# GLA level exponents and state exponents on the Vector engine issued one head ahead, with the head loop's last trip peeled off

A Trainium2 kernel in raw Bass, reviewed for correctness before it was run.

## The reference

~~~python
import math
import jax, jax.numpy as jnp
from jax import lax
import numpy as np
D_MODEL = 2048
BATCH = 1
SEQ = 256
DEPTH = 1
GRID_W = 64
CTX_LEN = 256
RET_HEADS = 4
RET_DK = 256
RET_DV = 256
GLA_HEADS = 4
GLA_DK = 128
GLA_DV = 256
GLA_LOW_RANK = 16
GLA_GATE_NORM = 16.0
CHUNK = 64
D_FF = ((8 * D_MODEL // 3 + 255) // 256) * 256
ROPE_BASE = 10000.0
EPS = 1e-6
RET_QK = RET_HEADS * RET_DK
RET_VW = RET_HEADS * RET_DV
GLA_KW = GLA_HEADS * GLA_DK
GLA_VW = GLA_HEADS * GLA_DV
SPLIT_SIZES = (RET_QK, RET_VW, GLA_KW, GLA_VW, 2 * GLA_LOW_RANK,
               RET_QK, RET_VW, GLA_KW, GLA_VW, D_MODEL, D_MODEL)
N_CTX_COLS = RET_QK + RET_VW + GLA_KW + GLA_VW + 2 * GLA_LOW_RANK
D_IN = sum(SPLIT_SIZES)
kernel_name = 'hybrid_retention_gla_block'
def rms_norm(t, w):
    tf = t.astype(jnp.float32)
    return tf * lax.rsqrt(jnp.mean(tf * tf, axis=-1, keepdims=True) + EPS) * w
def split_cols(p, sizes):
    offsets = []
    acc = 0
    for s in sizes[:-1]:
        acc += s
        offsets.append(acc)
    return jnp.split(p, offsets, axis=-1)
def to_heads(t, n_heads):
    b, l, _ = t.shape
    return t.reshape(b, l, n_heads, -1).transpose(0, 2, 1, 3).astype(jnp.float32)
def merge_heads(t):
    b, h, l, d = t.shape
    return t.transpose(0, 2, 1, 3).reshape(b, l, h * d)
def axial_rope_tables(pos_r, pos_c, dk):
    n_f = dk // 4
    inv = ROPE_BASE ** (-jnp.arange(n_f, dtype=jnp.float32) / n_f)
    ang = jnp.concatenate([pos_r[:, None] * inv, pos_c[:, None] * inv], axis=-1)
    return jnp.cos(ang), jnp.sin(ang)
def apply_rope(t, cos, sin):
    half = t.shape[-1] // 2
    t1, t2 = t[..., :half], t[..., half:]
    return jnp.concatenate([t1 * cos - t2 * sin, t1 * sin + t2 * cos], axis=-1)
def head_layer_norm(o):
    mu = jnp.mean(o, axis=-1, keepdims=True)
    var = jnp.mean(jnp.square(o - mu), axis=-1, keepdims=True)
    return (o - mu) * lax.rsqrt(var + EPS)
def head_rms_norm(o):
    return o * lax.rsqrt(jnp.mean(o * o, axis=-1, keepdims=True) + EPS)
def ctx_final_state(k, v, log_a):
    b = jnp.cumsum(log_a, axis=2)
    w = jnp.exp(b[:, :, -1:, :] - b)
    return jnp.einsum('bhjd,bhjv->bhdv', k * w, v)
def chunk_recurrence(q, k, v, log_a, s0, exclusive):
    bsz, nh, length, _ = q.shape
    dv = v.shape[-1]
    n_chunks = length // CHUNK
    scalar = log_a.shape[-1] == 1
    mask = jnp.tril(jnp.ones((CHUNK, CHUNK), dtype=bool), k=-1 if exclusive else 0)
    def chunks(t):
        return jnp.moveaxis(t.reshape(bsz, nh, n_chunks, CHUNK, t.shape[-1]), 2, 0)
    def step(s, inp):
        qc, kc, vc, ac = inp
        b = jnp.cumsum(ac, axis=2)
        b_last = b[:, :, -1:, :]
        diff = b[:, :, :, None, :] - b[:, :, None, :, :]
        decay = jnp.exp(jnp.where(mask[:, :, None], diff, -jnp.inf))
        if scalar:
            scores = jnp.einsum('bhid,bhjd->bhij', qc, kc) * decay[..., 0]
        else:
            scores = jnp.einsum('bhid,bhjd,bhijd->bhij', qc, kc, decay)
        o = (jnp.einsum('bhij,bhjv->bhiv', scores, vc)
             + jnp.einsum('bhid,bhdv->bhiv', qc * jnp.exp(b), s))
        s_new = (jnp.exp(b_last[:, :, 0, :, None]) * s
                 + jnp.einsum('bhjd,bhjv->bhdv', kc * jnp.exp(b_last - b), vc))
        return s_new, o
    _, o = lax.scan(step, s0, (chunks(q), chunks(k), chunks(v), chunks(log_a)))
    return jnp.moveaxis(o, 0, 2).reshape(bsz, nh, length, dv)
def bidirectional_recurrence(q, k, v, la_f, la_b, kc, vc, lac_f, lac_b):
    flip = lambda t: jnp.flip(t, axis=2)
    s_f = ctx_final_state(kc, vc, lac_f)
    s_b = ctx_final_state(flip(kc), flip(vc), flip(lac_b))
    o_f = chunk_recurrence(q, k, v, la_f, s_f, False)
    o_b = flip(chunk_recurrence(flip(q), flip(k), flip(v), flip(la_b), s_b, True))
    return o_f + o_b
def hybrid_mixer(h, hc, w_in, ret_decay, gla_a_up, gla_a_bias, ret_gn, gla_gn,
                 w_up_ret, w_up_gla, w_out, cos, sin):
    f32 = jnp.float32
    bsz, length, _ = h.shape
    lc = hc.shape[1]
    p = h @ w_in
    pc = hc @ w_in[:, :N_CTX_COLS]
    rk, rv, gk, gv, ga, rq, rg, gq, gg, gate_a, gate_b = split_cols(p, SPLIT_SIZES)
    rkc, rvc, gkc, gvc, gac = split_cols(pc, SPLIT_SIZES[:5])
    log_gamma = -jnp.exp(ret_decay.astype(f32))
    def ret_la(n, d):
        return jnp.broadcast_to(log_gamma[d][None, :, None, None], (bsz, RET_HEADS, n, 1))
    q_r = apply_rope(to_heads(rq, RET_HEADS), cos, sin) * (RET_DK ** -0.5)
    k_r = apply_rope(to_heads(rk, RET_HEADS), cos, sin)
    o_r = bidirectional_recurrence(q_r, k_r, to_heads(rv, RET_HEADS), ret_la(length, 0), ret_la(length, 1),
                                   to_heads(rkc, RET_HEADS), to_heads(rvc, RET_HEADS),
                                   ret_la(lc, 0), ret_la(lc, 1))
    o_r = merge_heads(head_layer_norm(o_r)) * ret_gn * jax.nn.silu(rg.astype(f32))
    y_ret = o_r @ w_up_ret
    def gla_la(a_low, d):
        z = a_low[..., d * GLA_LOW_RANK:(d + 1) * GLA_LOW_RANK] @ gla_a_up[d] + gla_a_bias[d]
        return to_heads(jax.nn.log_sigmoid(z.astype(f32)) / GLA_GATE_NORM, GLA_HEADS)
    q_g = to_heads(gq, GLA_HEADS) * (GLA_DK ** -0.5)
    o_g = bidirectional_recurrence(q_g, to_heads(gk, GLA_HEADS), to_heads(gv, GLA_HEADS),
                                   gla_la(ga, 0), gla_la(ga, 1),
                                   to_heads(gkc, GLA_HEADS), to_heads(gvc, GLA_HEADS),
                                   gla_la(gac, 0), gla_la(gac, 1))
    o_g = merge_heads(head_rms_norm(o_g)) * gla_gn * jax.nn.silu(gg.astype(f32))
    y_gla = o_g @ w_up_gla
    merged = jax.nn.sigmoid(gate_a.astype(f32)) * y_ret + jax.nn.sigmoid(gate_b.astype(f32)) * y_gla
    return merged @ w_out
def setup_inputs(seed: int = 0) -> dict:
    key = jax.random.key(seed)
    ks = jax.random.split(key, 24)
    f32 = jnp.float32
    def nrm(k, shape, scale):
        return jax.random.normal(k, shape, f32) * scale
    ret_init = np.log(-np.log(1.0 - np.exp(np.linspace(np.log(1.0 / 32), np.log(1.0 / 512), RET_HEADS))))
    ret_decay = jnp.asarray(ret_init, f32)[None, None, :] + nrm(ks[10], (DEPTH, 2, RET_HEADS), 0.05)
    return {
        'x': nrm(ks[0], (BATCH, SEQ, D_MODEL), 1.0),
        'c': nrm(ks[1], (BATCH, D_MODEL), 1.0),
        'ctx': nrm(ks[2], (BATCH, CTX_LEN, D_MODEL), 1.0),
        'c_ctx': nrm(ks[3], (D_MODEL,), 1.0),
        'w_mod': nrm(ks[4], (DEPTH, D_MODEL, 6 * D_MODEL), 0.5 * D_MODEL ** -0.5),
        'b_mod': nrm(ks[5], (DEPTH, 6 * D_MODEL), 0.01),
        'norm_mix_pre': 1.0 + nrm(ks[6], (DEPTH, D_MODEL), 0.05),
        'norm_mix_post': 1.0 + nrm(ks[7], (DEPTH, D_MODEL), 0.05),
        'norm_ffn_pre': 1.0 + nrm(ks[8], (DEPTH, D_MODEL), 0.05),
        'norm_ffn_post': 1.0 + nrm(ks[9], (DEPTH, D_MODEL), 0.05),
        'w_in': nrm(ks[11], (DEPTH, D_MODEL, D_IN), D_MODEL ** -0.5),
        'ret_decay': ret_decay,
        'gla_a_up': nrm(ks[12], (DEPTH, 2, GLA_LOW_RANK, GLA_KW), GLA_LOW_RANK ** -0.5),
        'gla_a_bias': nrm(ks[13], (DEPTH, 2, GLA_KW), 0.01),
        'ret_gn': 1.0 + nrm(ks[14], (DEPTH, RET_VW), 0.05),
        'gla_gn': 1.0 + nrm(ks[15], (DEPTH, GLA_VW), 0.05),
        'w_up_ret': nrm(ks[16], (DEPTH, RET_VW, D_MODEL), RET_VW ** -0.5),
        'w_up_gla': nrm(ks[17], (DEPTH, GLA_VW, D_MODEL), GLA_VW ** -0.5),
        'w_out': nrm(ks[18], (DEPTH, D_MODEL, D_MODEL), D_MODEL ** -0.5),
        'ffn_w_gate': nrm(ks[19], (DEPTH, D_MODEL, D_FF), D_MODEL ** -0.5),
        'ffn_w_up': nrm(ks[20], (DEPTH, D_MODEL, D_FF), D_MODEL ** -0.5),
        'ffn_w_down': nrm(ks[21], (DEPTH, D_FF, D_MODEL), D_FF ** -0.5),
    }
def reference(x, c, ctx, c_ctx, w_mod, b_mod, norm_mix_pre, norm_mix_post, norm_ffn_pre, norm_ffn_post,
              w_in, ret_decay, gla_a_up, gla_a_bias, ret_gn, gla_gn, w_up_ret, w_up_gla, w_out,
              ffn_w_gate, ffn_w_up, ffn_w_down):
    f32 = jnp.float32
    out_dtype = x.dtype
    length = x.shape[1]
    rows = length // GRID_W
    pos_r = jnp.repeat(jnp.arange(rows, dtype=f32), GRID_W)
    pos_c = jnp.tile(jnp.arange(GRID_W, dtype=f32), rows)
    cos, sin = axial_rope_tables(pos_r, pos_c, RET_DK)
    h_state = x.astype(f32)
    for i in range(DEPTH):
        mod = jax.nn.silu(c.astype(f32)) @ w_mod[i] + b_mod[i]
        sh1, sc1, g1, sh2, sc2, g2 = jnp.split(mod, 6, axis=-1)
        mod_c = jax.nn.silu(c_ctx.astype(f32)) @ w_mod[i][:, :2 * D_MODEL] + b_mod[i][:2 * D_MODEL]
        shc, scc = jnp.split(mod_c, 2)
        h = rms_norm(h_state, norm_mix_pre[i]) * (1.0 + sc1[:, None]) + sh1[:, None]
        hc = rms_norm(ctx, norm_mix_pre[i]) * (1.0 + scc) + shc
        y = hybrid_mixer(h, hc, w_in[i], ret_decay[i], gla_a_up[i], gla_a_bias[i], ret_gn[i], gla_gn[i],
                         w_up_ret[i], w_up_gla[i], w_out[i], cos, sin)
        h_state = h_state + g1[:, None] * rms_norm(y, norm_mix_post[i])
        h = rms_norm(h_state, norm_ffn_pre[i]) * (1.0 + sc2[:, None]) + sh2[:, None]
        y = (jax.nn.silu(h @ ffn_w_gate[i]) * (h @ ffn_w_up[i])) @ ffn_w_down[i]
        h_state = h_state + g2[:, None] * rms_norm(y, norm_ffn_post[i])
    return h_state.astype(out_dtype)
_drawn_inputs = setup_inputs
def setup_inputs(seed=0):
    import zlib
    import numpy as np
    out = dict(_drawn_inputs(seed))
    spreads = {}
    factors = {'b_mod': 3.098,
     'norm_mix_post': 3.506,
     'norm_ffn_pre': 2.85,
     'norm_ffn_post': 3.806,
     'gla_a_bias': 8.0,
     'ret_gn': 5.467,
     'gla_gn': 5.275}
    for name, (base, spread) in spreads.items():
        noise = np.random.default_rng([zlib.crc32(name.encode()), seed]).standard_normal(out[name].shape)
        drawn = base * np.exp(spread * noise) if base else spread * noise
        out[name] = __import__('jax').numpy.asarray(drawn.astype(out[name].dtype))
    for name, factor in factors.items():
        out[name] = (out[name] * factor).astype(out[name].dtype)
    return out
~~~

## The kernel before

This version passed the check below.

Parts that the change does not touch are left out, as marked.

~~~python
import math
from contextlib import ExitStack
import numpy as np
import concourse.bass as bass
from concourse import mybir
F32 = mybir.dt.float32
F32R = mybir.dt.float32r
U8 = mybir.dt.uint8
ALU = mybir.AluOpType
ACT = mybir.ActivationFunctionType
AX_X = mybir.AxisListType.X
P = 128
D = 2048
KT = D // P
L = 256
MT = L // P
N = 512
RH, RDK = 4, 256
GH, GDK, GDV = 4, 128, 256
LOW = 16
D_FF = ((8 * D // 3 + 255) // 256) * 256
C_RK, C_RV, C_GK, C_GV, C_GA = 0, 1024, 2048, 2560, 3584
C_RQ, C_RG, C_GQ, C_GG, C_GATE_A = 3616, 4640, 5664, 6176, 7200
D_IN = 11296
EPS = 1e-6
GATE_NORM = 16.0
CTX_BLOCKS = C_GA // N
LAT_BLOCKS = (D_IN - C_RQ) // N
FF_BLOCKS = D_FF // N
OUT_BLOCKS = D // N
RAW, SPLIT = 8, 4
MOD_BLOCKS = 8
QUARTERS = 4
LEVELS = [1, 2, 4, 8, 16, 32, 64, 128]
# ... lines 35 to 56 left out
def build(nc, x, c, ctx_in, c_ctx, w_mod, b_mod, norm_mix_pre, norm_mix_post, norm_ffn_pre, norm_ffn_post,
# ... lines 58 to 60 left out
    px = nc.dram_tensor("px", (L, D_IN), F32, kind="Internal").ap()
    pc = nc.dram_tensor("pc", (L, C_GA), F32, kind="Internal").ap()
    kwd = nc.dram_tensor("kwd", (2, L, GH * GDK), F32, kind="Internal").ap()
    gwd = nc.dram_tensor("gwd", (2, D), F32, kind="Internal").ap()
    accd = nc.dram_tensor("accd", (3, P, D), F32, kind="Internal").ap()
    hsd = nc.dram_tensor("hsd", (L, D), F32, kind="Internal").ap()
    with ExitStack() as ctx:
# ... lines 68 to 76 left out
        def S(name):
            if name not in sems:
                sems[name] = ctx.enter_context(nc.semaphore(name))
# ... lines 80 to 115 left out
        K = 1024
# ... lines 117 to 182 left out
        ps = ctx.enter_context(nc.psum_tensor("ps", [P, 8, N], F32))
# ... lines 184 to 206 left out
        S_CTX = len(opening) - 8
        S_LAT = S_CTX + 8 * CTX_BLOCKS
        S_UP = S_LAT + 8 * LAT_BLOCKS
        S_OUT = S_UP + 8 * OUT_BLOCKS
        S_FFN = S_OUT + 8 * OUT_BLOCKS
        DOWN_SLOTS = D_FF // P // 2
        S_DOWN = S_FFN + 16 * FF_BLOCKS
# ... lines 214 to 217 left out
        CHUNK_AT = [0, 2, 4, 6, 9, 11, 13, 15, 17, 19, 22, 24, 26, 28, 30, 31]
        XR_AT = list(range(5, 13))
# ... lines 220 to 222 left out
        def _(sp):
            def slot(s, j, src, k, col):
# ... lines 225 to 227 left out
                if not isinstance(s, int) or j >= RAW:
                    sp.wait_ge(w_low, s + (j - RAW + 1))
                sp.dma_start(raw[:, q, :, :], src[:, k:k + 2, bass.ds(col, N)]).then_inc(landed[q], 16)
            sp.dma_start(ident[:, :], k_ident).then_inc(S("rows_landed"), 16)
            r0 = 0
# ... lines 233 to 293 left out
        def _(pool):
# ... lines 295 to 358 left out
            def load(dst, src, col, name):
                pool.dma_start(dst, src[:, :, bass.ds(col, dst.shape[2])]).then_inc(S(name), 16)
            def load_g_qk(h):
                load(g_q[:, :, :], px_t, h * GDK + C_GQ, "g_qk_landed")
# ... lines 363 to 378 left out
            def load_g_gate(h):
                load(g_g[:, :, :], px_t, h * GDV + C_GG, "gates_landed")
            def head(i, last):
                pool.wait_ge(S("r_qk_landed"), i * 32 + 32)
                for n, t in enumerate((r_q, r_k)):
# ... lines 384 to 387 left out
                    pool.wait_ge(S("rope_prod"), i * 8 + (4 * n + 4))
                    pool.tensor_tensor(a, r_tmp[:, 0, :, :], r_tmp[:, 1, :, :], ALU.subtract).then_inc(S("rope_ready"), 1)
                    pool.tensor_tensor(b, r_tmp[:, 2, :, :], r_tmp[:, 3, :, :], ALU.add).then_inc(S("rope_ready"), 1)
                    pool.wait_ge(S("rope_ready"), i * 4 + (2 * n + 2))
# ... lines 392 to 436 left out
            head(RH - 1, True)
            pool.wait_ge(S("gla_head_done"), RH + 1)
            pool.wait_ge(S("ret_head_done"), RH + 1)
            pool.wait_ge(stored[2], 16 * 12)
            pool.wait_ge(stored[3], 16 * 12)
# ... lines 442 to 455 left out
            pool.dma_start(hs[:, :, :], x.rearrange("(m p) n -> p m n", p=P)).then_inc(S("res_landed"), 16)
            pool.dma_start(g1w[:, :], gwd[0:1, :].broadcast_to([P, D])).then_inc(S("res_landed"), 16)
            pool.dma_start(acc2[:, :, :], accd.rearrange("g p n -> p g n")).then_inc(S("acc_landed"), 16)
            pool.wait_ge(S("ssy_ready"), 2)
# ... lines 460 to 471 left out
            pool.dma_start(hs2[:, :, :], hsd.rearrange("(m p) n -> p m n", p=P)).then_inc(S("end_landed"), 16)
            pool.dma_start(g2w[:, :], gwd[1:2, :].broadcast_to([P, D])).then_inc(S("end_landed"), 16)
            pool.wait_ge(S("ssy_ready"), 4)
            pool.tensor_tensor(rstd[:, 0:MT], ssq[:, 0:MT], minus_half[:, 0:MT], ALU.pow).then_inc(S("rstd_ready"), 1)
        @block.scalar
        def _(act):
# ... lines 478 to 486 left out
            def stage_ctx(b, group):
                act.wait_ge(w_used, b * 8 + (S_CTX + 8))
                for m in range(4):
                    if not isinstance(b, int) or b > 0:
                        act.wait_ge(stored[m], b * 16)
                    act.activation(stage[:, m, :], bank(4 * group + m), ACT.Copy).then_inc(staged[m], 1)
            def store_ctx(b):
                for m in range(4):
                    act.wait_ge(staged[m], b + 1)
                    act.dma_start((px if m < 2 else pc)[m % 2 * P:(m % 2 + 1) * P, bass.ds(b * N, N)], stage[:, m, :])\
                        .then_inc(stored[m], 16)
            def store_lat(i, t):
                for m in range(2):
                    b = 2 * (t % 2) + m
                    act.wait_ge(staged[b], i + (CTX_BLOCKS + t // 2 + 1))
                    act.dma_start(px[m * P:(m + 1) * P, bass.ds(i * (2 * N) + (C_RQ + t * N), N)], stage[:, b, :])\
                        .then_inc(stored[b], 16)
            def stage_lat(i, t):
# ... lines 505 to 509 left out
            def load_chunk(i, n, g, k):
                if not isinstance(i, int) or n >= 2:
                    act.wait_ge(S("wm_used"), i * 16 + (n - 1))
                act.dma_start(wm[:, n % 2, :], w_mod_k[:, k, bass.ds(i * D + (2 + g) * D, D)])\
                    .then_inc(S(f"wm_landed{n % 2}"), 16)
            act.wait_ge(S("cols_turned"), 1)
# ... lines 516 to 553 left out
            for j in range(8):
# ... lines 555 to 559 left out
                load_chunk(0, j + 1, 0, j + 1)
            with act.Fori(0, 2) as i:
                for u in range(2):
                    for j in range(8):
# ... lines 564 to 579 left out
            def at_pre(p):
# ... lines 581 to 596 left out
                if p in (17, 18):
                    d = p - 17
                    act.wait_ge(S("sums_done"), d + 1)
                    act.activation(cum[:, d, :, :], bank(4, 4).rearrange("p (h n) -> p h n", h=GH)[:, :, 0:L + 1],
                                   ACT.Copy).then_inc(S("cum_ready"), 1)
                if p in (19, 20):
                    d = p - 19
                    act.wait_ge(S("ctx_sums_done"), d + 1)
                    act.activation(kw[:, d, :, :], bank(4 + 2 * d, 2).rearrange("p (m n) -> p m n", m=MT), ACT.Exp,
                                   scale=1.0 / GATE_NORM).then_inc(S("kw_exp"), 1)
# ... lines 607 to 609 left out
                if p in (40, 42, 44, 46):
# ... lines 611 to 615 left out
                    act.activation(dmat[:, h, 0:2, :], dist[:, 2, :, :], ACT.Exp, scale=lg[:, h:h + 1])
                    act.activation(d_ctx[:, h, :, :], dist[:, 3, :, :], ACT.Exp, scale=lg[:, RH + h:RH + h + 1])\
                        .then_inc(S("dctx_exp"), 1)
            for t in range(7):
                for j in range(8):
                    if j == 0 and t == 0:
                        stage_ctx(6, 0)
                    if j == 1 and t == 0:
                        store_ctx(6)
                    if j == 4 and t > 0:
                        stage_lat(0, t - 1)
                    if j == 5 and t > 0:
                        store_lat(0, t - 1)
                    at_pre(8 * t + j)
                    split(S_LAT + 8 * t, j)
                    n = late_chunk(8 * t + j)
                    if n is not None and n + 1 < 4 * KT:
                        load_chunk(0, n + 1, *chunk_of(n + 1))
            with act.Fori(0, RH) as i:
                for p in range(16):
                    if p in (4, 12):
                        stage_lat(i, 6 + (p - 4) // 8)
                    if p in (5, 13):
                        store_lat(i, 6 + (p - 4) // 8)
                    if p == 1:
                        act.wait_ge(S("g_qk_turned"), i + 1)
                        act.activation(g_qkt[:, 0, :], bank(6)[:, 0:L], ACT.Copy, scale=GDK ** -0.5)\
                            .then_inc(S("g_qkt_ready"), 1)
                        act.activation(g_qkt[:, 1, :], bank(6)[:, L:2 * L], ACT.Copy).then_inc(S("g_qkt_ready"), 1)
                        act.wait_ge(S("g_st_arg"), i + 1)
                        act.activation(g_st[:, 1, :], g_st[:, 1, :], ACT.Exp, scale=1.0 / GATE_NORM)\
                            .then_inc(S("g_st_exp"), 1)
                        act.activation(g_st[:, 0:1, :], cum[:, 0, bass.ds(i, 1), 1:L + 1], ACT.Exp, scale=1.0 / GATE_NORM)\
                            .then_inc(S("g_st_exp"), 1)
                    if p in (2, 6):
                        act.wait_ge(S("g_arg_ready"), i * 2 + (1 + p // 4))
                        act.activation(g_arg[:, :, :, :], g_arg[:, :, :, :], ACT.Exp, scale=1.0 / GATE_NORM)\
                            .then_inc(S("g_exp_ready"), 1)
                    if p == 3:
                        act.wait_ge(S("g_state_done"), i + 1)
                        act.activation(g_s[:, :, :], bank(6).rearrange("p (d n) -> p d n", d=2), ACT.Copy)\
                            .then_inc(S("g_s_ready"), 1)
                    if p == 4:
                        act.wait_ge(S("r_kc_turned"), i + 1)
                        act.activation(r_kt[:, 0:2, :], bank(4).rearrange("p (f n) -> p f n", f=2), ACT.Copy)\
                            .then_inc(S("r_kct_ready"), 1)
                    if p == 7:
                        act.wait_ge(S("r_qk_turned"), i + 1)
                        act.activation(r_qt[:, :, :], bank(5).rearrange("p (f n) -> p f n", f=2), ACT.Copy,
                                       scale=RDK ** -0.5).then_inc(S("r_qkt_ready"), 1)
                        act.activation(r_kt[:, 2:4, :], bank(4).rearrange("p (f n) -> p f n", f=2), ACT.Copy)\
                            .then_inc(S("r_qkt_ready"), 1)
                    if p == 9:
                        act.wait_ge(S("g_levels_done"), i * 2 + 2)
                        act.activation(g_a[:, 2:4, :], bank(7)[:, L:2 * L].rearrange("p (a n) -> p a n", a=2), ACT.Copy)\
                            .then_inc(S("g_cross_ready"), 1)
                    if p == 10:
                        act.wait_ge(S("gates_landed"), i * 32 + 32)
                        act.activation(g_g[:, :, :], g_g[:, :, :], ACT.Silu).then_inc(S("g_silu"), 1)
                        act.activation(r_g[:, :, :], r_g[:, :, :], ACT.Silu).then_inc(S("r_silu"), 1)
                    split(i * 16 + (S_LAT + 8 * 7), p)
            for g in range(2):
                act.wait_ge(S("ret_head_done" if g == 0 else "gla_head_done"), RH + 1)
                act.activation(o_hi[:, g, :, :], o_t[:, g, :, :], ACT.Copy).then_inc(S("o_hi_ready"), 1)
            def turn_merged(n):
                act.wait_ge(S("turned"), n + 1)
                act.activation(h_hi[:, bass.ds(n * 4, 4), :], bank(4, 2).rearrange("p (q n) -> p q n", q=4), ACT.Copy)\
                    .then_inc(S("turned_hi"), 1)
            def up_block(s, n, prev):
                for j in range(8):
                    if j == 4 and prev is None:
                        stage_lat(0, 14)
                    if j == 5 and prev is None:
                        store_lat(0, 14)
                    if j == 6 and prev is not None:
                        turn_merged(prev)
                    if j >= 6:
# ... lines 693 to 696 left out
            up_block(S_UP, 0, None)
            with act.Fori(0, OUT_BLOCKS - 1) as i:
                up_block(i * 8 + (S_UP + 8), i + 1, i)
            def square_y(n, jk, slots, first):
                pair = 1 - n % 2
                act.wait_ge(w_used, slots)
                for m in range(MT):
                    if first + n + m > 0:
                        act.wait_ge(S("y_square"), 2 * (first + n) + m)
                    act.activation(jk[:, 0:N], bank(2 * pair + m), ACT.Square, accum_out=ssy[:, m, n:n + 1])\
                        .then_inc(S("y_square"), 1)
# ... lines 708 to 721 left out
            def turn_hidden(n):
                act.wait_ge(S("turned"), n + (OUT_BLOCKS + 1))
                act.activation(hid_hi[:, bass.ds(n * 4, 4), :], bank(4, 2).rearrange("p (q n) -> p q n", q=4), ACT.Copy)\
                    .then_inc(S("turned_hi"), 1)
            def ffn_block(s, n, prev):
                for j in range(16):
                    if prev is None and j < 8:
# ... lines 729 to 736 left out
                        act.activation(h_hi[:, 2 * j:2 * j + 2, :], h2f[:, j % 2, :, :], ACT.Copy).then_inc(S("h2_hi_ready"), 1)
                    if prev is not None and j == 6:
                        turn_hidden(prev)
                    if j == 12:
                        act.wait_ge(w_used, n * 16 + (S_FFN + 8))
                        if prev is not None:
                            act.wait_ge(S("hid_n_ready"), n)
                        act.activation(sg[:, :, :], bank(2, 2).rearrange("p (m n) -> p m n", m=MT), ACT.Silu)\
                            .then_inc(S("silu_ready"), 1)
                    if prev is None and j == 15:
                        act.wait_ge(S("gw_turned"), 2)
                        act.wait_ge(S("gw_stored"), 16)
                        act.activation(gw_rows[:, :], bank(6)[0:KT, 0:P], ACT.Copy).then_inc(S("gw_rows_ready"), 1)
                    if prev is not None or j >= 4:
                        split(s, j)
            ffn_block(S_FFN, 0, None)
            act.wait_ge(S("hs_stored"), 16 * MT)
            with act.Fori(0, FF_BLOCKS - 1) as i:
                ffn_block(i * 16 + (S_FFN + 16), i + 1, i)
            for n in range(OUT_BLOCKS):
# ... lines 757 to 764 left out
        def _(dve):
            def split(s, j):
# ... lines 767 to 769 left out
                dve.tensor_tensor(w_lo[:, j % SPLIT, :, :], raw[:, j % RAW, :, :],
                                  w_hi[:, j % SPLIT, :, :].bitcast(F32), ALU.subtract).then_inc(w_low, 1)
            def add_chunk(i, n, g, k):
                b = n % 2
                a = acc[:, bass.ds(i + g, 1), :].rearrange("p o n -> p (o n)")
                dve.wait_ge(S(f"wm_landed{b}"), i * 128 + 16 * (n // 2 + 1))
                if k == 0:
# ... lines 777 to 784 left out
            dve.tensor_tensor(c4[:, 2:4, :], csil[:, :].rearrange("p (s k) -> p s k", s=2), c4[:, 0:2, :].bitcast(F32),
                              ALU.subtract).then_inc(S("c4_ready"), 1)
            dve.wait_ge(S("square"), 4)
            dve.tensor_scalar(ssq[:, :], ssq[:, :], 1.0 / D, EPS, ALU.mult, ALU.add).then_inc(S("ssq_ready"), 1)
# ... lines 789 to 791 left out
            def modulate(q):
                dve.wait_ge(S("cols_ready"), 3)
                dve.wait_ge(S("mod_cols_done"), 2 * q + 2)
                for a in range(2):
                    k = slice(a * KT + 4 * q, a * KT + 4 * q + 4)
                    dve.tensor_tensor(mod_t[:, k, :], bank(6)[:, 0:64].rearrange("p (k s) -> p k s", s=2)[:, k, :],
                                      cols[:, 80:112].rearrange("p (k o) -> p k o", o=1)[:, k, :].broadcast_to([P, 4, 2]),
                                      ALU.add).then_inc(S("mod_ready"), 1)
                dve.wait_ge(S("mod_ready"), 2 * q + 2)
# ... lines 801 to 823 left out
            for j in range(8):
                add_chunk(0, j, 0, j)
                split(S_CTX + 8, j)
            with dve.Fori(0, 2) as i:
                for u in range(2):
                    for j in range(8):
# ... lines 830 to 832 left out
            for j in range(8):
                add_chunk(0, 40 + j, *chunk_of(40 + j))
                split(S_CTX + 48, j)
            dve.wait_ge(S("ga_hi_ready"), 1)
            dve.tensor_tensor(ga_hl[:, :, 1, :], ga_w[:, :, :], ga_hl[:, :, 0, :].bitcast(F32), ALU.subtract)\
                .then_inc(S("ga_lo_ready"), 1)
            def at_pre(p):
                if p in (8, 14):
                    d = (p - 8) // 6
                    t = la[:, d, :, :].rearrange("p m n -> p (m n)")
                    dve.wait_ge(S("la_step"), 3 * d + 3)
                    dve.scalar_tensor_tensor(out=t, in0=bank(4, 4), scalar=0.0, in1=t, op0=ALU.min, op1=ALU.subtract)\
                        .then_inc(S("la_ready"), 1)
                if p in (20, 21):
                    d = p - 20
                    dve.wait_ge(S("kw_exp"), d + 1)
                    dve.wait_ge(S("gkc_landed"), 16)
                    dve.tensor_tensor(kw[:, d, :, :], kw[:, d, :, :], gkc[:, :, :], ALU.mult).then_inc(S("kw_ready"), 1)
                if p == 39:
                    gate_weight(0, bank(4), 1)
            def gate_weight(d, src, done):
                dve.wait_ge(S("partitions_added"), done)
                dve.tensor_tensor(gw_cols[:, d, :], src[:, 0:KT], cols2[:, 48 * d:48 * d + KT], ALU.add)\
                    .then_inc(S("mod2_part"), 1)
                dve.wait_ge(S("mod2_part"), 1 + 4 * d)
                dve.tensor_tensor(gw_cols[:, d, :], gw_cols[:, d, :], cols2[:, (4 + d) * KT:(5 + d) * KT], ALU.mult)\
                    .then_inc(S("mod2_part"), 1)
            for t in range(7):
                for j in range(8):
                    at_pre(8 * t + j)
                    n = late_chunk(8 * t + j)
                    if n is not None:
                        add_chunk(0, n, *chunk_of(n))
                    split(S_LAT + 8 * t, j)
            def exponents(i, first):
                for e in range(4):
                    h = LEVELS[first + e]
                    n = L // (2 * h)
                    def view(d, a):
                        return cum[:, d, bass.ds(i, 1), a:a + L].rearrange("p o (b u e) -> p (o b) u e", u=2, e=h)
                    def mid(d):
                        return view(d, 0)[:, :, 1, 0:1].broadcast_to([P, n, h])
                    q = g_arg[:, 0, e, :].rearrange("p (b u e) -> p b u e", u=2, e=h)
                    k = g_arg[:, 1, e, :].rearrange("p (b u e) -> p b u e", u=2, e=h)
                    dve.tensor_tensor(q[:, :, 1, :], view(0, 1)[:, :, 1, :], mid(0), ALU.subtract)
                    dve.tensor_tensor(q[:, :, 0, :], mid(1), view(1, 0)[:, :, 0, :], ALU.subtract)
                    dve.tensor_tensor(k[:, :, 0, :], mid(0), view(0, 1)[:, :, 0, :], ALU.subtract)
                    last = dve.tensor_tensor(k[:, :, 1, :], view(1, 0)[:, :, 1, :], mid(1), ALU.subtract)
                last.then_inc(S("g_arg_ready"), 1)
            def hold(n):
                dve.memset(spare[:, n:n + 1], 0.0)
            def weigh(i, r):
                dve.wait_ge(S("g_exp_ready"), i * 2 + (r + 1))
                for a in range(2):
                    last = dve.tensor_tensor(g_arg[:, a, :, :], g_arg[:, a, :, :],
                                             g_qkt[:, a:a + 1, :].broadcast_to([P, 4, L]), ALU.mult)
                last.then_inc(S("g_qk_ready"), 1)
            def pick(i, r, n):
                dve.wait_ge(S("g_levels_done"), i * 2 + (r + 1))
                if r == 1:
                    dve.wait_ge(S("g_cross_ready"), i + 1)
                for e in range(n):
                    if r == 1 or e > 0:
                        dve.wait_ge(S("g_picked"), i * 7 + (4 * r + e))
                    else:
                        dve.wait_ge(S("g_diag_ready"), i + 1)
                    hold(4 * r + e)
                    src = bank(6, 2)[:, e * L:(e + 1) * L].rearrange("p (a n) -> p a n", a=2)
                    dve.copy_predicated(g_a[:, 0:2, :],
                                        mask[:, 4 * r + e:4 * r + e + 1, :].broadcast_to([P, 2, P]), src)\
                        .then_inc(S("g_picked"), 1)
            dve.wait_ge(S("dctx_ready"), RH)
            with dve.Fori(0, RH) as i:
                for p in range(16):
                    if p == 0:
                        exponents(i, 0)
                        dve.tensor_tensor(g_st[:, 1:2, :], cum[:, 1, bass.ds(i, 1), L:L + 1].broadcast_to([P, 1, L]),
                                          cum[:, 1, bass.ds(i, 1), 0:L], ALU.subtract).then_inc(S("g_st_arg"), 1)
                    if p == 3:
                        dve.wait_ge(S("g_qkt_ready"), i * 2 + 2)
                        weigh(i, 0)
                        dve.wait_ge(S("g_st_exp"), i * 2 + 2)
                        dve.tensor_tensor(g_st[:, :, :], g_st[:, :, :], g_qkt[:, 0:1, :].broadcast_to([P, 2, L]), ALU.mult)\
                            .then_inc(S("g_st_ready"), 1)
                        dve.wait_ge(S("g_diag_done"), i + 1)
                        dve.tensor_tensor(g_a[:, 0:2, :], bank(7)[:, 0:L].rearrange("p (a n) -> p a n", a=2),
                                          ident[:, :].rearrange("p (o n) -> p o n", o=1).broadcast_to([P, 2, P]),
                                          ALU.mult).then_inc(S("g_diag_ready"), 1)
                    if p == 5:
                        pick(i, 0, 4)
                        exponents(i, 4)
                    if p == 7:
                        weigh(i, 1)
                    if p == 8:
                        dve.wait_ge(S("r_scores_done"), i + 1)
                        dve.tensor_tensor(r_a[:, :, :], bank(4, 2).rearrange("p (a n) -> p a n", a=4),
                                          dmat[:, bass.ds(i, 1), :, :].rearrange("p o a n -> p (o a) n"), ALU.mult)\
                            .then_inc(S("r_a_ready"), 1)
                    if p == 10:
                        pick(i, 1, 3)
                        dve.wait_ge(S("r_o_done"), i + 1)
                        for m in range(MT):
                            dve.bn_stats(stats[:, 0, m, :], bank(4)[:, m * RDK:(m + 1) * RDK]).then_inc(S("r_stat"), 1)
                        dve.wait_ge(S("r_stat"), i * 4 + 2)
                        hold(8)
                        for m in range(MT):
                            dve.bn_aggr(mv[:, 0, m, :], stats[:, 0, m, :]).then_inc(S("r_stat"), 1)
                        dve.wait_ge(S("r_stat"), i * 4 + 4)
                        dve.tensor_scalar(mv[:, 0, :, 1:2], mv[:, 0, :, 1:2], EPS, None, ALU.add)\
                            .then_inc(S("r_var_ready"), 1)
                    if p == 11:
                        dve.wait_ge(S("g_o_done"), i + 1)
                        for m in range(MT):
                            dve.bn_stats(stats[:, 1, m, :], bank(6)[:, m * GDV:(m + 1) * GDV]).then_inc(S("g_stat"), 1)
                        dve.wait_ge(S("g_stat"), i * 5 + 2)
                        hold(7)
                        for m in range(MT):
                            dve.bn_aggr(mv[:, 1, m, :], stats[:, 1, m, :]).then_inc(S("g_stat"), 1)
# ... lines 951 to 957 left out
                    if p == 12:
                        dve.wait_ge(S("r_silu"), i + 1)
                        for m in range(MT):
                            dve.scalar_tensor_tensor(out=r_g[:, m, :], in0=bank(4)[:, m * RDK:(m + 1) * RDK],
                                                     scalar=mv[:, 0, m, 0:1], in1=r_g[:, m, :],
                                                     op0=ALU.subtract, op1=ALU.mult).then_inc(S("r_centred"), 1)
                        dve.wait_ge(S("r_rstd_ready"), i + 1)
                        dve.wait_ge(S("r_centred"), i * 2 + 2)
                        for m in range(MT):
                            last = dve.tensor_scalar(r_g[:, m, :], r_g[:, m, :], hr[:, 0, m, :], None, ALU.mult)
                        last.then_inc(S("r_on_ready"), 1)
                    if p == 13:
                        dve.wait_ge(S("g_rstd_ready"), i + 1)
                        dve.wait_ge(S("g_silu"), i + 1)
                        for m in range(MT):
                            last = dve.scalar_tensor_tensor(out=g_g[:, m, :], in0=bank(6)[:, m * GDV:(m + 1) * GDV],
                                                            scalar=hr[:, 1, m, :], in1=g_g[:, m, :],
                                                            op0=ALU.mult, op1=ALU.mult)
                        last.then_inc(S("g_on_ready"), 1)
                    if p == 14:
                        dve.wait_ge(S("r_on_turned"), i + 1)
                        dve.tensor_tensor(o_t[:, 0, bass.ds(i * 2, 2), :], bank(5).rearrange("p (a n) -> p a n", a=2),
                                          cols[:, bass.ds(i * 2 + 64, 2)].rearrange("p (a o) -> p a o", o=1)
                                          .broadcast_to([P, 2, L]), ALU.mult).then_inc(S("ret_head_done"), 1)
                    if p == 15:
                        dve.wait_ge(S("g_on_turned"), i + 1)
                        dve.tensor_tensor(o_t[:, 1, bass.ds(i * 2, 2), :], bank(7).rearrange("p (a n) -> p a n", a=2),
                                          cols[:, bass.ds(i * 2 + 72, 2)].rearrange("p (a o) -> p a o", o=1)
                                          .broadcast_to([P, 2, L]), ALU.mult).then_inc(S("gla_head_done"), 1)
                    split(i * 16 + (S_LAT + 8 * 7), p)
            for g in range(2):
                dve.wait_ge(S("o_hi_ready"), g + 1)
                dve.tensor_tensor(o_lo[:, g, :, :], o_t[:, g, :, :], o_hi[:, g, :, :].bitcast(F32), ALU.subtract)\
                    .then_inc(S("o_lo_ready"), 1)
            def merge(j, n):
                if j in (0, 4):
                    g = j // 4
                    dve.wait_ge(w_used, n * 8 + (S_UP + 4 + 4 * g))
                    dve.wait_ge(S(f"gate_ready{g}"), n + 1)
                    dve.tensor_tensor(up_t[:, g, :, :], bank(2 - 2 * g, 2).rearrange("p (m n) -> p m n", m=MT),
                                      gate_s[:, g, :, :], ALU.mult).then_inc(S(f"gate_used{g}"), 1)
                if j == 4:
                    dve.wait_ge(S("gate_used0"), n + 1)
                    dve.wait_ge(S("gate_used1"), n + 1)
                    dve.tensor_tensor(mg[:, :, :], up_t[:, 0, :, :], up_t[:, 1, :, :], ALU.add).then_inc(S("mg_ready"), 1)
                if j == 6:
                    hh = bass.ds(n * 4, 4)
                    dve.wait_ge(S("turned_hi"), n + 1)
                    dve.tensor_tensor(h_lo[:, hh, :], bank(4, 2).rearrange("p (q n) -> p q n", q=4),
                                      h_hi[:, hh, :].bitcast(F32), ALU.subtract).then_inc(S("turned_lo"), 1)
            for j in range(8):
                split(S_UP, j)
            with dve.Fori(0, OUT_BLOCKS - 1) as i:
                for j in range(8):
                    merge(j, i)
                    split(i * 8 + (S_UP + 8), j)
            def scale_y(n, yy, w, first):
                pair = 1 - n % 2
                dve.wait_ge(S("y_square"), 2 * (first + n + 1))
                if first + n == 0:
                    dve.wait_ge(S("res_landed"), 32)
                if first > 0 and n == 0:
                    dve.wait_ge(S("end_landed"), 32)
                dve.tensor_tensor(yy[:, :, n * N:(n + 1) * N], bank(2 * pair, 2).rearrange("p (m n) -> p m n", m=MT),
                                  w[:, n * N:(n + 1) * N].rearrange("p (o n) -> p o n", o=1).broadcast_to([P, MT, N]),
                                  ALU.mult).then_inc(S("y_scaled"), 1)
            for n in range(OUT_BLOCKS):
# ... lines 1025 to 1056 left out
            def hidden(j, n):
# ... lines 1058 to 1062 left out
                if j == 6:
                    hh = bass.ds(n * 4, 4)
                    dve.wait_ge(S("turned_hi"), n + (OUT_BLOCKS + 1))
                    dve.tensor_tensor(hid_lo[:, hh, :], bank(4, 2).rearrange("p (q n) -> p q n", q=4),
                                      hid_hi[:, hh, :].bitcast(F32), ALU.subtract).then_inc(S("turned_lo"), 1)
            for j in range(16):
                if j < 8:
                    dve.wait_ge(S("h2_hi_ready"), j + 1)
                    dve.tensor_tensor(h_lo[:, 2 * j:2 * j + 2, :], h2f[:, j % 2, :, :],
                                      h_hi[:, 2 * j:2 * j + 2, :].bitcast(F32), ALU.subtract).then_inc(S("h2_lo_ready"), 1)
                if j >= 4:
                    split(S_FFN, j)
            with dve.Fori(0, FF_BLOCKS - 1) as i:
                for j in range(16):
                    hidden(j, i)
# ... lines 1078 to 1095 left out
        def _(pe):
            def products(s, j, k, last_k, tiles, first_bank):
# ... lines 1098 to 1101 left out
                for e in range(2):
                    for n, (hi, lo, m) in enumerate(tiles):
                        o = bank(first_bank + n)
                        kk, c = k + e, slice(m * P, (m + 1) * P)
                        pe.matmul(o, hi[:, kk, c], w_hi[:, q, e, :], start=kk == 0, stop=False)
                        pe.matmul(o, hi[:, kk, c], w_lo[:, q, e, :], start=False, stop=False)
                        last = pe.matmul(o, lo[:, kk, c], w_hi[:, q, e, :], start=False, stop=kk == last_k)
                last.then_inc(w_used, 1)
            LAT = [(h_hi, h_lo, 0), (h_hi, h_lo, 1)]
            CTX = LAT + [(hc_hi, hc_lo, 0), (hc_hi, hc_lo, 1)]
# ... lines 1112 to 1116 left out
            def take_mod_columns(n):
# ... lines 1118 to 1122 left out
                for r in range(4):
                    k = (n % 2) * KT + (n // 2) * 4 + r
                    last = pe.matmul(bank(6)[:, 2 * k:2 * k + 2], mod_row[:, n, r * P:(r + 1) * P], take[:, :],
                                     start=True, stop=True)
                last.then_inc(S("mod_cols_done"), 1)
            for s, (kind, n, j) in enumerate(opening):
# ... lines 1129 to 1144 left out
                if s + 5 in XR_AT:
                    if s + 5 == XR_AT[0]:
                        pe.wait_ge(S("diag_ready"), 4)
                    for k in (2 * XR_AT.index(s + 5), 2 * XR_AT.index(s + 5) + 1):
                        if k >= 4:
                            pe.wait_ge(S("xr_ready_odd" if k % 2 else "xr_ready"), (k - 4) // 2 + 1)
                        for m in range(4):
                            last = pe.matmul(bank(k % 4)[:, m * P:(m + 1) * P], xn[:, m, k * P:(k + 1) * P],
                                             diag0[:, m, :], start=True, stop=True)
                        last.then_inc(S("x_turned"), 1)
                if s - 2 in mod_end and s < mod_end[-1]:
# ... lines 1156 to 1178 left out
            def at_pre(p):
# ... lines 1180 to 1198 left out
                if p in (18, 19):
                    d = p - 18
                    pe.wait_ge(S("cum_ready"), 2)
                    for q in range(MT):
                        for m in range(MT):
                            t = (after if d == 0 else before)[:, m, q * P:(q + 1) * P]
                            last = pe.matmul(bank(4 + 2 * d + q), t, la[:, d, 2 + m, :], start=m == 0, stop=m == MT - 1)
                    last.then_inc(S("ctx_sums_done"), 1)
                if p == 37:
                    pe.wait_ge(S("wm_used"), 4 * KT)
                    pe.wait_ge(S("kw_exp"), 2)
                    add_partitions(acc, 0, bank(4), 0)
                if p == 40:
                    turn_gate_weight(0, bank(5))
            def add_partitions(sums, g, dst, first):
                for k in range(KT):
                    last = pe.matmul(dst[:, first + k:first + k + 1], sums[:, g, k * P:(k + 1) * P], ones[:, :],
# ... lines 1216 to 1415 left out
            for n in range(OUT_BLOCKS):
# ... lines 1417 to 1422 left out
                HID = [(hid_hi, hid_lo, 0), (hid_hi, hid_lo, 1)]
# ... lines 1424 to 1429 left out
STACKED = ["w_mod", "b_mod", "norm_mix_pre", "norm_mix_post", "norm_ffn_pre", "norm_ffn_post", "w_in", "ret_decay",
        "gla_a_up", "gla_a_bias", "ret_gn", "gla_gn", "w_up_ret", "w_up_gla", "w_out", "ffn_w_gate", "ffn_w_up",
        "ffn_w_down"]
def kernel(**inputs):
# ... lines 1434 to 1441 left out
    args = {n: nc.dram_tensor(f"in_{n}", a.shape, mybir.dt.from_np(a.dtype), kind="ExternalInput").ap()
            for n, a in arrays.items()}
    out = nc.dram_tensor("result", (L, D), F32, kind="ExternalOutput").ap()
# ... lines 1445 to 1448 left out
~~~

## The change

The change takes the first group of GLA decay exponents, and the state exponents, off the start of each head. Head 0's are computed in the last pre-head block (`t == 6`), and those of head i+1 in slots 12 to 15 of head i. The Scalar engine can then run its first `Exp` on `g_arg` at slot 1 and the Vector engine can weigh it at slot 2. To leave out the prefetch in the final head, the Vector loop body becomes `head(i, last)`, run by `Fori(0, RH - 1)` and once more for the last head.

~~~diff
--- before.py
+++ after.py
@@ -646,9 +646,9 @@
                         act.activation(g_st[:, 1, :], g_st[:, 1, :], ACT.Exp, scale=1.0 / GATE_NORM)\
                             .then_inc(S("g_st_exp"), 1)
                         act.activation(g_st[:, 0:1, :], cum[:, 0, bass.ds(i, 1), 1:L + 1], ACT.Exp, scale=1.0 / GATE_NORM)\
                             .then_inc(S("g_st_exp"), 1)
-                    if p in (2, 6):
+                    if p in (1, 6):
                         act.wait_ge(S("g_arg_ready"), i * 2 + (1 + p // 4))
                         act.activation(g_arg[:, :, :, :], g_arg[:, :, :, :], ACT.Exp, scale=1.0 / GATE_NORM)\
                             .then_inc(S("g_exp_ready"), 1)
                     if p == 3:
@@ -856,30 +856,39 @@
                     .then_inc(S("mod2_part"), 1)
                 dve.wait_ge(S("mod2_part"), 1 + 4 * d)
                 dve.tensor_tensor(gw_cols[:, d, :], gw_cols[:, d, :], cols2[:, (4 + d) * KT:(5 + d) * KT], ALU.mult)\
                     .then_inc(S("mod2_part"), 1)
+            def exponents(i, level):
+                e, h = level % 4, LEVELS[level]
+                n = L // (2 * h)
+                def view(d, a):
+                    return cum[:, d, bass.ds(i, 1), a:a + L].rearrange("p o (b u e) -> p (o b) u e", u=2, e=h)
+                def mid(d):
+                    return view(d, 0)[:, :, 1, 0:1].broadcast_to([P, n, h])
+                q = g_arg[:, 0, e, :].rearrange("p (b u e) -> p b u e", u=2, e=h)
+                k = g_arg[:, 1, e, :].rearrange("p (b u e) -> p b u e", u=2, e=h)
+                dve.tensor_tensor(q[:, :, 1, :], view(0, 1)[:, :, 1, :], mid(0), ALU.subtract)
+                dve.tensor_tensor(q[:, :, 0, :], mid(1), view(1, 0)[:, :, 0, :], ALU.subtract)
+                dve.tensor_tensor(k[:, :, 0, :], mid(0), view(0, 1)[:, :, 0, :], ALU.subtract)
+                last = dve.tensor_tensor(k[:, :, 1, :], view(1, 0)[:, :, 1, :], mid(1), ALU.subtract)
+                if e == 3:
+                    last.then_inc(S("g_arg_ready"), 1)
+            def state_exponents(i):
+                dve.tensor_tensor(g_st[:, 1:2, :], cum[:, 1, bass.ds(i, 1), L:L + 1].broadcast_to([P, 1, L]),
+                                  cum[:, 1, bass.ds(i, 1), 0:L], ALU.subtract).then_inc(S("g_st_arg"), 1)
             for t in range(7):
                 for j in range(8):
                     at_pre(8 * t + j)
                     n = late_chunk(8 * t + j)
                     if n is not None:
                         add_chunk(0, n, *chunk_of(n))
+                    if t == 6 and j == 0:
+                        dve.wait_ge(S("ctx_sums_done"), 2)
+                    if t == 6 and j < 4:
+                        exponents(0, j)
+                    if t == 6 and j == 4:
+                        state_exponents(0)
                     split(S_LAT + 8 * t, j)
-            def exponents(i, first):
-                for e in range(4):
-                    h = LEVELS[first + e]
-                    n = L // (2 * h)
-                    def view(d, a):
-                        return cum[:, d, bass.ds(i, 1), a:a + L].rearrange("p o (b u e) -> p (o b) u e", u=2, e=h)
-                    def mid(d):
-                        return view(d, 0)[:, :, 1, 0:1].broadcast_to([P, n, h])
-                    q = g_arg[:, 0, e, :].rearrange("p (b u e) -> p b u e", u=2, e=h)
-                    k = g_arg[:, 1, e, :].rearrange("p (b u e) -> p b u e", u=2, e=h)
-                    dve.tensor_tensor(q[:, :, 1, :], view(0, 1)[:, :, 1, :], mid(0), ALU.subtract)
-                    dve.tensor_tensor(q[:, :, 0, :], mid(1), view(1, 0)[:, :, 0, :], ALU.subtract)
-                    dve.tensor_tensor(k[:, :, 0, :], mid(0), view(0, 1)[:, :, 0, :], ALU.subtract)
-                    last = dve.tensor_tensor(k[:, :, 1, :], view(1, 0)[:, :, 1, :], mid(1), ALU.subtract)
-                last.then_inc(S("g_arg_ready"), 1)
             def hold(n):
                 dve.memset(spare[:, n:n + 1], 0.0)
             def weigh(i, r):
                 dve.wait_ge(S("g_exp_ready"), i * 2 + (r + 1))
@@ -901,17 +910,14 @@
                     dve.copy_predicated(g_a[:, 0:2, :],
                                         mask[:, 4 * r + e:4 * r + e + 1, :].broadcast_to([P, 2, P]), src)\
                         .then_inc(S("g_picked"), 1)
             dve.wait_ge(S("dctx_ready"), RH)
-            with dve.Fori(0, RH) as i:
+            def head(i, last):
                 for p in range(16):
-                    if p == 0:
-                        exponents(i, 0)
-                        dve.tensor_tensor(g_st[:, 1:2, :], cum[:, 1, bass.ds(i, 1), L:L + 1].broadcast_to([P, 1, L]),
-                                          cum[:, 1, bass.ds(i, 1), 0:L], ALU.subtract).then_inc(S("g_st_arg"), 1)
-                    if p == 3:
+                    if p == 2:
                         dve.wait_ge(S("g_qkt_ready"), i * 2 + 2)
                         weigh(i, 0)
+                    if p == 3:
                         dve.wait_ge(S("g_st_exp"), i * 2 + 2)
                         dve.tensor_tensor(g_st[:, :, :], g_st[:, :, :], g_qkt[:, 0:1, :].broadcast_to([P, 2, L]), ALU.mult)\
                             .then_inc(S("g_st_ready"), 1)
                         dve.wait_ge(S("g_diag_done"), i + 1)
@@ -919,9 +925,10 @@
                                           ident[:, :].rearrange("p (o n) -> p o n", o=1).broadcast_to([P, 2, P]),
                                           ALU.mult).then_inc(S("g_diag_ready"), 1)
                     if p == 5:
                         pick(i, 0, 4)
-                        exponents(i, 4)
+                        for e in range(4):
+                            exponents(i, 4 + e)
                     if p == 7:
                         weigh(i, 1)
                     if p == 8:
                         dve.wait_ge(S("r_scores_done"), i + 1)
@@ -983,9 +990,16 @@
                         dve.wait_ge(S("g_on_turned"), i + 1)
                         dve.tensor_tensor(o_t[:, 1, bass.ds(i * 2, 2), :], bank(7).rearrange("p (a n) -> p a n", a=2),
                                           cols[:, bass.ds(i * 2 + 72, 2)].rearrange("p (a o) -> p a o", o=1)
                                           .broadcast_to([P, 2, L]), ALU.mult).then_inc(S("gla_head_done"), 1)
+                    if p >= 12 and not last:
+                        exponents(i + 1, p - 12)
+                    if p == 15 and not last:
+                        state_exponents(i + 1)
                     split(i * 16 + (S_LAT + 8 * 7), p)
+            with dve.Fori(0, RH - 1) as i:
+                head(i, False)
+            head(RH - 1, True)
             for g in range(2):
                 dve.wait_ge(S("o_hi_ready"), g + 1)
                 dve.tensor_tensor(o_lo[:, g, :, :], o_t[:, g, :, :], o_hi[:, g, :, :].bitcast(F32), ALU.subtract)\
                     .then_inc(S("o_lo_ready"), 1)
~~~

## The check

The check is the build for the chip, then a run in the instruction-level simulator with its race detector on. The run must end, and the outputs must be finite and agree with the reference within bounds. The ways it can end:

A. it passes
B. a data race: two accesses to the same memory (SBUF, PSUM or DRAM) that nothing orders, a PSUM bank conflict among them
C. a semaphore race: a wait that different increments can meet, or an increment or clear that is not ordered with a wait and can change what the wait sees
D. deadlock or hang: instructions wait on each other for ever, whether the build finds the cycle, the simulator stops, or the run times out
E. NaN or inf turns up in an output or on the way
F. wrong values: finite, but they differ from the reference by more than the check allows
G. a read of memory that was never written or still holds another tile's data, or an access out of bounds
H. the build refuses the kernel: no space, an operand or instruction that the hardware rules do not allow, or a check of the builder such as low-precision accumulation
I. the chip stops the program with an error

## The review, before the run

**Prefetch guard (least trusted).** The body is now `def head(i, last)`, and the prefetch is guarded by `if p >= 12 and not last` and `if p == 15 and not last`. The unchanged body also uses `last` as a local. At `p == 12` it runs `last = dve.tensor_scalar(r_g[:, m, :], ...)` followed by `last.then_inc(S("r_on_ready"), 1)`. At `p == 13` it runs `last = dve.scalar_tensor_tensor(...)`.

Both assignments rebind the parameter. The `p == 12` block stands above the guard in the same iteration. When the guard is first evaluated with `p >= 12`, `last` is therefore an instruction object, which is truthy, and no longer `False`. `not last` is false at p = 12, 13, 14 and 15, so neither `exponents(i + 1, ...)` nor `state_exponents(i + 1)` is emitted in any trip.

**Counts that result.**
- `g_st_arg`: the only increment is `state_exponents(0)` in `t == 6`, a total of 1. The Scalar engine waits for `i + 1` at p = 1, so head 0 needs 1 and is satisfied. Head 1 needs 2, which never comes.
- `g_arg_ready`: 1 from `t == 6`, then one per head at p = 5. Head 0 needs 1 and 2, both met. Head 1 needs 3 at p = 1, and the count stays at 2.

In head 1 the Scalar engine increments `g_qkt_ready` twice and then stops at the `g_st_arg` wait, ahead of its `split(..., 1)`. No `w_hi` is produced for that slot. The Vector engine's `split` subtracts `w_hi` from `raw`, so it cannot go on. Even past that point, `weigh(1, 0)` would wait for `g_exp_ready` to reach 3. The Tensor engine gets no more weights and the weight loads stop behind `w_low`. Nothing can release the Scalar engine.

**Counts as designed.** Had the guard worked, `g_arg_ready` would be 2i+1 before slot 1 of head i and 2i+2 after its slot 5. These match `i * 2 + (1 + p // 4)` for p in (1, 6).

**`g_arg` reuse.** Writing it at slots 12 to 15 would be safe. `pick(i, 1, 3)` at slot 10 has already waited for `g_levels_done` at `i * 2 + 2`, so the Tensor engine's reads are over. The second group at p = 5 still follows `pick(i, 0, 4)`.

**`g_st` reuse.** Safe at slot 15, because slot 11 waited for `g_o_done`.

**`cum` at `t == 6`.** Ordered. The Tensor engine waits for `cum_ready` at 2 before the matmuls that raise `ctx_sums_done`, and the Vector engine waits for `ctx_sums_done` at 2.

**Storage shared with earlier buffers.** The allocation is not shown. Head 0's `g_arg` and `g_st` are now written before the `dctx_ready` wait. If either shares bytes with `d_ctx` or another buffer still live, that would be a race. The chosen `ctx_sums_done` wait suggests the author looked at `la`, whose context rows those matmuls read. This stays a small risk.

**Scalar move to slot 1.** `g_qkt` and `g_st` are handled before the `g_arg` exponential in the same slot. The Vector engine needs both only from slot 2, so the move creates no cycle.

**Order seen by the Tensor engine.** `g_qk_ready`, `g_st_ready` and `g_diag_ready` still arrive in that order, and no PSUM bank gets a new reader or writer.

**Indices and build.** `bass.ds` already takes plain integers in `add_chunk(0, ...)`, so `head(RH - 1, True)` builds. `i + 1` reaches at most 3 in the loop. `e = level % 4` selects the right plane for levels 0 to 7. An early return or missing increment of this kind is not a build error in itself.

**Numerics.** The formulas are unchanged, and no wrong value can reach the output because the run does not finish.

Chances: A 3%, B 3%, C 1%, D 90%, E 0.5%, F 1%, G 0.5%, H 0.5%, I 0.5%.

Forecast: D

## The result

The version deadlocked.

~~~text
DeadlockException: Deadlock detected!
simulate(): machine quiescent with 7 timeline(s) still parked — deadlock:
  core 0 I-10519: parked on SemWait { wait: SyncWait { sync_type: semaphore, id: 109, ant_name: Some("w_low_ready"), wait_mode: sem_ge_reg, wait_value: None, wait_reg: Some("SP_tmp_595") }, receive_overhead_ns: 0 }
  core 0 I-10556: parked on SemWait { wait: SyncWait { sync_type: semaphore, id: 169, ant_name: Some("r_qk_turned"), wait_mode: sem_ge_reg, wait_value: None, wait_reg: Some("Pool_tmp_1262") }, receive_overhead_ns: 8 }
  core 0 I-10591: parked on DeviceAcquire { device: Engine { engine: Activation, component: WAIT_STAGE }, role: OTHER, parts: DeviceParts { mask: 65535, mode: 0 } }
  core 0 I-10609: parked on DeviceAcquire { device: Engine { engine: DVE, component: WAIT_STAGE }, role: OTHER, parts: DeviceParts { mask: 65535, mode: 0 } }
  core 0 I-2454: parked on SemWait { wait: SyncWait { sync_type: semaphore, id: 209, ant_name: Some("g_st_arg"), wait_mode: sem_ge_reg, wait_value: None, wait_reg: Some("Activation_tmp_2448") }, receive_overhead_ns: 8 }
  core 0 I-4038: parked on SemWait { wait: SyncWait { sync_type: semaphore, id: 108, ant_name: Some("w_high_ready"), wait_mode: sem_ge_reg, wait_value: None, wait_reg: Some("DVE_tmp_4035") }, receive_overhead_ns: 7 }
  core 0 I-7427: parked on SemWait { wait: SyncWait { sync_type: semaphore, id: 238, ant_name: Some("g_qk_ready"), wait_mode: sem_ge_reg, wait_value: None, wait_reg: Some("PE_tmp_7423") }, receive_overhead_ns: 12 }
  The program has branches, so an instruction said to be still to come may never run.
  Core 0: ACT is stuck at I-2454 (Activation, kernel.py:646): g_st_arg (Sem209) is 1 and must be >= 2. Everything found on this core that adds to it has run; DVE I-4014 (TensorTensor, kernel.py:876) is the last in program order.
  Core 0: PE is stuck at I-7427 (RegisterAlu, just before kernel.py:1286): g_qk_ready (Sem238) is 2 and must be >= 3. DVE I-4048 (TensorTensor, kernel.py:896) adds 1 on each pass of its loop, and DVE is stuck in that loop at I-4038; 3 more instructions would add to it.
  Core 0: PL is stuck at I-10556 (FusedRegOps, just before kernel.py:360): r_qk_turned (Sem169) is 1 and must be >= 2. PE I-7482 (Matmult, kernel.py:1297) adds 1 on each pass of its loop, and PE is stuck in that loop at I-7427; 1 more instruction would add to it.
[cut]
~~~

## The repair

A later version passed the same check. Against the failing version:

~~~diff
--- before.py
+++ after.py
@@ -905,19 +905,19 @@
                         dve.wait_ge(S("g_picked"), i * 7 + (4 * r + e))
                     else:
                         dve.wait_ge(S("g_diag_ready"), i + 1)
                     hold(4 * r + e)
                     src = bank(6, 2)[:, e * L:(e + 1) * L].rearrange("p (a n) -> p a n", a=2)
                     dve.copy_predicated(g_a[:, 0:2, :],
                                         mask[:, 4 * r + e:4 * r + e + 1, :].broadcast_to([P, 2, P]), src)\
                         .then_inc(S("g_picked"), 1)
             dve.wait_ge(S("dctx_ready"), RH)
-            def head(i, last):
+            def head(i, final):
                 for p in range(16):
                     if p == 2:
                         dve.wait_ge(S("g_qkt_ready"), i * 2 + 2)
                         weigh(i, 0)
                     if p == 3:
                         dve.wait_ge(S("g_st_exp"), i * 2 + 2)
                         dve.tensor_tensor(g_st[:, :, :], g_st[:, :, :], g_qkt[:, 0:1, :].broadcast_to([P, 2, L]), ALU.mult)\
                             .then_inc(S("g_st_ready"), 1)
                         dve.wait_ge(S("g_diag_done"), i + 1)
@@ -985,21 +985,21 @@
                         dve.wait_ge(S("r_on_turned"), i + 1)
                         dve.tensor_tensor(o_t[:, 0, bass.ds(i * 2, 2), :], bank(5).rearrange("p (a n) -> p a n", a=2),
                                           cols[:, bass.ds(i * 2 + 64, 2)].rearrange("p (a o) -> p a o", o=1)
                                           .broadcast_to([P, 2, L]), ALU.mult).then_inc(S("ret_head_done"), 1)
                     if p == 15:
                         dve.wait_ge(S("g_on_turned"), i + 1)
                         dve.tensor_tensor(o_t[:, 1, bass.ds(i * 2, 2), :], bank(7).rearrange("p (a n) -> p a n", a=2),
                                           cols[:, bass.ds(i * 2 + 72, 2)].rearrange("p (a o) -> p a o", o=1)
                                           .broadcast_to([P, 2, L]), ALU.mult).then_inc(S("gla_head_done"), 1)
-                    if p >= 12 and not last:
+                    if p >= 12 and not final:
                         exponents(i + 1, p - 12)
-                    if p == 15 and not last:
+                    if p == 15 and not final:
                         state_exponents(i + 1)
                     split(i * 16 + (S_LAT + 8 * 7), p)
             with dve.Fori(0, RH - 1) as i:
                 head(i, False)
             head(RH - 1, True)
             for g in range(2):
                 dve.wait_ge(S("o_hi_ready"), g + 1)
                 dve.tensor_tensor(o_lo[:, g, :, :], o_t[:, g, :, :], o_hi[:, g, :, :].bitcast(F32), ALU.subtract)\
                     .then_inc(S("o_lo_ready"), 1)
~~~

## Which parts matter

Each of these was run through the same check:

- only the part of the repair at lines 914 to 914 (from `def head(i, last):`) of the failing version: deadlocked, as before

## Why

**The fault.** `def head(i, last):` receives a flag, and the body it wraps already uses `last` as a scratch name. At `p == 12` the body runs `last = dve.tensor_scalar(r_g[:, m, :], r_g[:, m, :], hr[:, 0, m, :], None, ALU.mult)`. At `p == 13` it runs `last = dve.scalar_tensor_tensor(...)`. Both rebind the parameter.

The guards `if p >= 12 and not last:` and `if p == 15 and not last:` stand below those blocks in the same slot loop. By the time a guard is evaluated with `p >= 12`, `last` is an instruction object, so `not last` is false. The Python that builds `head(i, False)` therefore emits neither `exponents(i + 1, p - 12)` nor `state_exponents(i + 1)`.

**The count.** The only `g_st_arg` increment left is `state_exponents(0)` in the `t == 6` block. The tool agrees: `g_st_arg (Sem209) is 1 and must be >= 2`, and the last instruction that adds to it is at kernel.py:876, the `dve.tensor_tensor` inside `state_exponents`. The Scalar wait requires `i + 1`, so a need of 2 means i = 1, the second head.

**Order of events.** In code order the missing increment belongs to the Vector engine at slot 15 of head 0. The waiter is the Scalar engine at slot 1 of head 1, which comes later. The Vector engine has already left head 0 and is parked at I-4038 on `w_high_ready`. That is ahead of I-4048 (kernel.py:896, the multiply in `weigh`). The Scalar engine's `split` for slot 1 stands behind its own `g_st_arg` wait.

So the Scalar engine waits for an instruction that does not exist, and the Vector engine waits for the Scalar engine. The Tensor engine waits for `g_qk_ready` at 3 and has 2, the two `weigh` calls of head 0. The Pool engine waits for `r_qk_turned`, which the Tensor engine raises. These are consequences. `g_arg_ready` is short as well: it would be 2 where head 1 needs `1 * 2 + 1 = 3`. The Scalar engine stops before that wait.

**The repair.** It renames the flag to `final` in the signature and in both guards. The body can no longer overwrite it, so heads 0 to 2 emit the prefetch.
- `g_st_arg` then totals 1 + 3 = 4, the need of head 3.
- `g_arg_ready` totals 1 from `t == 6`, 4 from slot 5 and 3 from slot 15. That is 8, which matches `3 * 2 + 2`.

This cures the fault: the missing instructions now exist, and no wait was loosened.

The run of the signature line alone deadlocked as before. With only that line changed, the guards still read `last`, now a plain local that holds the same instruction objects. No unassigned read arises, because `p >= 12 and` short-circuits in the earlier slots. The guard lines are what restore the increments. They need the renamed parameter to have a `final` to read. By the counts, the signature with only one of the two guards would leave `g_st_arg` or `g_arg_ready` short in head 1 (not run).

The move of the Scalar exponential from slot 2 to slot 1, the early work in `t == 6` and the peeled last head were all kept by the repair. None of them causes this deadlock.

**Not settled.** That the instruction object counts as true is inferred from the missing increment; no printed line states it. The output is cut, and it gives no value for `g_arg_ready`. What the two instructions parked on `WAIT_STAGE` are is not explained.

## On a chip

A chip would hang too: the increments are absent from the program itself, so the Scalar engine's wait for `g_st_arg` at 2 can never be met. The Trainium skill ("Debugging Trainium Hangs") names unsatisfiable semaphore waits as a cause of hangs; the runtime reports an execute that outlives its time limit as `NRT_TIMEOUT` or as status 1204. No chip run is shown.

## The review in hindsight

The review was right. The deciding step was reading the unchanged body together with the new signature: "Both assignments rebind the parameter", followed by the remark that the `p == 12` block stands above the guard. It then counted `g_st_arg` to 1 against a need of 2 in head 1, which is the number the tool printed.

It took the returned instruction object to be truthy without a line that shows it, and the result bears this out. It also foresaw that the Vector engine would stop in `split` for lack of `w_hi`, and I-4038 parked on `w_high_ready` agrees.

One downstream detail differs in emphasis. The review has the Tensor engine run out of weights, while the tool shows it parked on `g_qk_ready` at 2 of 3.

## What to carry to other kernels

When a loop body is wrapped in a function to peel a trip, check every parameter name against the names the old body assigns, above all scratch names such as `last`. A flag that is overwritten raises no build error here: the instructions it guards are simply not emitted. Then count each semaphore's increments as actually emitted, trip by trip, against the value that each wait needs at that point. When such a name is repaired, change every place that reads it as the flag, since the signature alone left the deadlock as it was.
